# A change to a kernel

A Trainium2 kernel in raw Bass. Each change is traced through the code before it is run; then its result is given, and at the end why.

## The inputs

From the reference program:

~~~python
D_MODEL = 1024
BATCH = 1
SEQ = 256
DEPTH = 2
CHUNK = 64
HG_HEADS = 4
HG_DK = 128
HG_W = HG_HEADS * HG_DK
RET_HEADS = 4
RET_DK = 128
RET_DV = 256
RET_QK = RET_HEADS * RET_DK
RET_V = RET_HEADS * RET_DV
ML_HEADS = 4
ML_DK = 128
ML_DV = 256
ML_QK = ML_HEADS * ML_DK
ML_V = ML_HEADS * ML_DV
CONV_W = 4
D_FF = 4 * D_MODEL
EPS = 1e-6
GATE_CAP = 15.0
ROPE_BASE = 10000.0
N_EVEN = (DEPTH + 1) // 2
N_ODD = DEPTH // 2
EVEN_IN = 4 * HG_W + 2 * RET_QK + 2 * RET_V
EVEN_OUT = HG_W + RET_V
ODD_IN = 2 * ML_QK + 2 * ML_V + 2 * ML_HEADS
DEPTH_2 = 1
DN_HEADS = 4
DN_HEAD_DIM = 128
DN_WIDTH = DN_HEADS * DN_HEAD_DIM
DN_CONV = 4
DN_CHUNK = 64
MB_HEADS = 8
MB_HEAD_DIM = 64
MB_WIDTH = MB_HEADS * MB_HEAD_DIM
MB_BLOCK = 256
MB_TOPK = 3
MB_QCHUNK = 32
N_BRANCH = 2
IN_COLS = 4 * DN_WIDTH + 2 * DN_HEADS + 4 * MB_WIDTH + N_BRANCH * D_MODEL
NORM_EPS = 1e-6
_drawn_inputs = setup_inputs
def setup_inputs(seed=0):
    out = dict(first_inputs(seed))
    for name, value in second_inputs(seed + 1).items():
        if name != "x":
            out[name + "_2"] = value
    return out
def setup_inputs(seed=0):
    import zlib
    import numpy as np
    out = dict(_drawn_inputs(seed))
    spreads = {}
    factors = {'hg_lower_bound': 2.918,
     'od_conv_b': 7.428,
     'g_pre_2': 8.0,
     'g_post_2': 8.0,
     'a_log_2': 5.963,
     'dn_norm_g_2': 8.0}
    for name, (base, spread) in spreads.items():
        noise = np.random.default_rng([zlib.crc32(name.encode()), seed]).standard_normal(out[name].shape)
        drawn = base * np.exp(spread * noise) if base else spread * noise
        out[name] = jnp.asarray(drawn.astype(out[name].dtype))
    for name, factor in factors.items():
        out[name] = (out[name] * factor).astype(out[name].dtype)
    return out
~~~

## The kernel

This version passes the check below. Parts that the changes do not touch are left out, as marked.

~~~python
from contextlib import ExitStack
import numpy as np
import concourse.bass as bass
import concourse.mybir as mybir
from concourse.alu_op_type import AluOpType as ALU
F32 = mybir.dt.float32
F32R = mybir.dt.float32r
BF16 = mybir.dt.bfloat16
ACT = mybir.ActivationFunctionType
AX = mybir.AxisListType.X
P = 128
T = 256
# ... lines 13 to 23 left out
def plan_tiles():
    tiles = []
    def feature_major(name, w, c0):
        for i in range(2):
            tiles.append((name, "A", w, c0 + 256 * i, 0))
    def token_major(name, w, c0):
        for i in range(2):
            tiles.append((name, "B", w, c0, 512 * i))
    def rows(name, w, r0, n):
        for i in range(n // 256):
            tiles.append((name, "C", w, r0 + 256 * i, 0))
    for i, name in enumerate(["hf", "hq", "hi", "rq", "rk", "rv0", "rv1", "hg", "rg0", "rg1"]):
        c0 = {"hf": 512, "hq": 0, "hi": 1024, "hg": 1536}.get(name, 2048 + 512 * (i - 3))
        if name.startswith("rv"):
            c0 = 3072 + 512 * int(name[2])
        if name.startswith("rg"):
            c0 = 4096 + 512 * int(name[2])
        (feature_major if name in ("hf", "hq", "rq", "rk") else token_major)(name, "ev_w_in", c0)
    rows("ev_out", "ev_w_out", 0, 1536)
    def mlp(l):
        feature_major(f"up{l}_0", f"mlp_w1_{l}", 0)
        for i in range(8):
            if i < 7:
                feature_major(f"up{l}_{i + 1}", f"mlp_w1_{l}", 512 * (i + 1))
            if i < 6:
                j = 3 * l + i // 2
                tiles.append((f"ada{j}", "B", "w_ada", 512 * j, 512 * (i % 2)))
            rows(f"down{l}_{i}", f"mlp_w2_{l}", 512 * i, 512)
    mlp(0)
    for i, name in enumerate(["mq", "mk", "mv0", "mv1", "mo0", "mo1"]):
        (feature_major if i < 2 else token_major)(name, "od_w_in", 512 * i)
    rows("od_out", "od_w_out", 0, 1024)
    mlp(1)
    feature_major("dk", "w_in", 512)
    feature_major("dq", "w_in", 0)
    token_major("dz", "w_in", 1536)
    feature_major("dv", "w_in", 1024)
    feature_major("bq", "w_in", 2056)
    feature_major("bk", "w_in", 2056 + 512)
    token_major("bv", "w_in", 2056 + 1024)
    token_major("bz", "w_in", 2056 + 1536)
    for i in range(2):
        token_major(f"gd{i}", "w_in", 4104 + 512 * i)
    rows("dn_out", "w_proj_dn", 0, 512)
    for i in range(2):
        token_major(f"gm{i}", "w_in", 4104 + 1024 + 512 * i)
    rows("mb_out", "w_proj_mb", 0, 512)
    rows("out", "w_out", 0, 1024)
    return tiles
TILES = plan_tiles()
FIRST = {}
LAST = {}
ORDINAL = []
for _n, _t in enumerate(TILES):
    FIRST.setdefault(_t[0], _n)
    LAST[_t[0]] = _n + 1
    ORDINAL.append(sum(not t[0].startswith("ada") for t in TILES[:_n]))
ORDINAL.append(sum(not t[0].startswith("ada") for t in TILES))
def is_ada(n):
    return TILES[n][0].startswith("ada")
def past(name, left):
    n = LAST[name]
    while left and n < len(TILES):
        left -= not is_ada(n)
        n += 1
    return n
def ada_summed(l, i):
    j = 3 * l + i // 2
    return f"ada{j}" if i % 2 == 1 and i < 6 and j < 4 else None
def plan_lin():
    g = ["*n0a", "*n0b", "hf", "hq", "hi", "rq", "rk", "rv0", "rv1", "hg", "rg0", "rg1", "*y0a", "*y0b", "*y0c"]
    def mlp(l):
        out = [f"n{l}c0", f"n{l}c1"]
        for i in range(8):
            if i < 7:
                out.append(f"up{l}_{i + 1}")
            if i == 0:
                out.append(f"*up{l}_0")
            if ada_summed(l, i):
                out.append("*" + ada_summed(l, i))
        return out
    g += mlp(0)
    g += ["n1a0", "n1a1", "*mrowg", "*mq", "mk", "mv0", "mv1", "*mrow", "mo0", "*mden", "mo1", "*y1a", "*y1b"]
    g += mlp(1)
    g += ["n2a0", "n2a1", "*drowg", "*dk", "dq", "*dkn", "dz", "dv", "*dqn", "*dbeta", "*drow", "*dkt", "bq",
          "*deg", "*dvt", "bk", "bv", "bz", "gd0", "*gate", "gd1", "*dyt", "*bt0", "*bt1", "*bt2",
          "gm0", "*by", "gm1", "*byt", "*y2a", "*y2b"]
    return g
_LIN = plan_lin()
LIN = {name.lstrip("*"): n for n, name in enumerate(_LIN)}
SPECIAL = {name[1:]: n for n, name in enumerate([g for g in _LIN if g[0] == "*"])}
def level_masks():
    s, t = np.arange(P)[:, None], np.arange(P)[None, :]
    out = [s == t]
    for m in LEVELS:
        out.append((s // (2 * m) == t // (2 * m)) & (s % (2 * m) < m) & (t % (2 * m) >= m))
    return np.concatenate(out, 1).astype(np.uint16) * np.uint16(0x3F80)
def constants():
    f = np.float32
    s, t = np.arange(P)[:, None], np.arange(P)[None, :]
    ident = np.eye(P, dtype=f)
    ones = np.ones((P, P), f)
    causal = np.concatenate([(s <= t), np.ones((P, P)), (s <= t)], 1).astype(f)
    below = np.where(t <= s, 0.0, NEG)
    block = np.concatenate([below, np.zeros((P, P)), below], 1).astype(f)
    reset = np.broadcast_to(np.arange(T) % CHUNK != 0, (P, T)).astype(f)
    table = {"ident": ident, "ones": ones, "causal": causal, "block": block, "reset": reset}
    dk = 128
    w = np.arange(T)[None, :] - np.arange(P)[:, None]
    decay = [np.where(w >= 0, np.exp(np.log1p(-2.0 ** (-5 - h)) * np.maximum(w, 0)) * dk ** -0.5, 0.0) for h in range(H)]
    half = dk // 2
    freq = f(10000.0) ** (-np.arange(half, dtype=f) / f(half))
    ang = (np.arange(T, dtype=f)[None, :] * freq[:, None]).astype(f).astype(np.float64)
    cos, sin = np.cos(ang), np.sin(ang)
    even = {"decay": np.concatenate(decay, 1), "cos": np.concatenate([np.tile(cos, (2, 2))], 1),
            "sin": np.concatenate([np.tile(-sin, (1, 2)), np.tile(sin, (1, 2))], 0)}
    return table, {k: v.astype(f) for k, v in even.items()}
def offsets(table):
    at, out = 0, {}
    for k, v in table.items():
        out[k] = (at, at + v.shape[1])
        at += v.shape[1]
    return out, at
_C, _CE = constants()
C_AT, C_W = offsets(_C)
CE_AT, CE_W = offsets(_CE)
COLS = [("n0g", 8), ("n0m", 8), ("n1g", 8), ("n1m", 8), ("gpre", 8), ("hlb", 12), ("hgn", 1), ("retn", 2), ("mln", 2),
        ("dnn", 1), ("convw", 32), ("convb", 8), ("convd", 48), ("bshift", 8), ("bscale", 8), ("c", 8),
        ("wg1", 64), ("wg2", 64), ("gateb", 2), ("alog", 1), ("dtb", 1)]
COL = {}
_at = 0
for _k, _w in COLS:
    COL[_k] = _at
    _at += _w
NCOL = _at
ROWS = ["n0post", "n0mpost", "n1post", "n1mpost", "bgate", "gpost"]
O_AT = dict(q=0, k=1024, v=2048, og=4096, w=6144, pt=7680, rows=9216, junk=13568, pre=15616, y=0)
S_AT = dict(k=0, q=1024, v=2048, bq=3072, qg=4096, vb=5120, D=6144, at=7168, X=8192, Y=9216, Pm=10240, am=11264,
            qk=13312, z=14336, rows=15360,
            pre=10240,
            sqk=9216, sqq=8192, dia=6144, beta=8192,
            kbg=4608, ke=16640, v0=8192, v1=8704, S=10240, wt=10752,
            bk=1024, bv=2048, bz=0, grow=15360, sig_gd0=7168, sig_gd1=6144,
            ydn=11264, s=8192, pt=11264, ymb=7168, mix=4096, sig_gm0=8192, sig_gm1=9216)
ARENA = 17920
E_AT = dict(qs=0, k=1024, b=2048, D=3072, Z0=4096, Z1=5120, scd=6144, sco=7168, vhg=7680, rq=8704, rk=9728,
            ghg=10752, rv=11776, gret=13824, even=15872, y=0, pt=3072, junk=4608)
LEAD = dict(xs=8192, bias=4096, z=11264, diag=17408, r=17664)
SUMS = ["ev_out", "down0_7", "od_out", "down1_7", "out"]
def build(nc, weights, cols, rows, const, const_even, masks, x_in, out, stop=None):
    with ExitStack() as ctx:
        def sb(name, shape, dt=F32):
            return ctx.enter_context(nc.sbuf_tensor(name, shape, dt))
        def sem(name):
            return ctx.enter_context(nc.semaphore(name))
        raw_at = -(-nc.sbuf_base // 32) * 32
        raw = sb("raw", [P, RAW, TILE])
        w_lo = nc.alloc_sbuf_tensor_at("w_lo", [P, RAW, TILE], F32R, offset=raw_at)
        w_hi = sb("w_hi", [P, SPLIT, TILE], F32R)
        x = sb("x", [P, TT, D])
        h_hi = sb("h_hi", [P, 12, T], F32R)
        h_lo = sb("h_lo", [P, 12, T], F32R)
        f_hi = sb("f_hi", [P, 2, 4, T], F32R)
        f_lo = sb("f_lo", [P, 2, 4, T], F32R)
        rowbuf = sb("rowbuf", [P, D])
        ada_acc = sb("ada_acc", [P, 2, 512])
        colbuf = sb("colbuf", [P, NCOL])
        cst = sb("cst", [P, C_W])
# ... lines 192 to 196 left out
        acc = ctx.enter_context(nc.psum_tensor("acc", [P, 2048], F32))
# ... lines 198 to 213 left out
        acc_done = sem("acc_done")
# ... lines 215 to 221 left out
        dve_step = sem("dve_step")
        ss_ready = sem("ss_ready")
# ... lines 224 to 296 left out
            def after(s, n=1):
                seen[s.name] = seen.get(s.name, 0) + n
                eng.wait_ge(s, seen[s.name])
# ... lines 300 to 311 left out
        def accumulated(eng, name, t, c):
            if t == 0 or c == 0:
                eng.wait_ge(acc_done, 3 * SUMS.index(name) + 2 * t + c + 1)
            else:
                eng.wait_ge(tile_used, ORDINAL[LAST[name]])
# ... lines 317 to 367 left out
        def _(pe):
# ... lines 369 to 392 left out
            def project_token_major(name, halves=(0, 1), token_tiles=(0, 1)):
                if 0 in halves:
                    open_pair(name)
                for i in halves:
                    hi, lo = split_tile(FIRST[name] + i)
                    for t in token_tiles:
                        for k in range(4):
                            h = [part[:, t * P:(t + 1) * P] for part in chunk(4 * i + k)]
                            mm = passes(pair(name)[:, t * 512:(t + 1) * 512], *h,
                                        hi[:, k * 512:(k + 1) * 512], lo[:, k * 512:(k + 1) * 512],
                                        i == 0 and k == 0, i == 1 and k == 3)
                    if 1 in token_tiles:
                        mm.then_inc(tile_used, 1)
# ... lines 406 to 581 left out
            project_token_major("hi")
# ... lines 583 to 587 left out
            project_token_major("rv0")
            level_scores(3)
            project_token_major("rv1")
            level_scores(4)
            project_token_major("hg")
            level_scores(5)
            project_token_major("rg0")
# ... lines 595 to 603 left out
            project_token_major("rg1", (0,))
# ... lines 605 to 620 left out
            project_token_major("rg1", (1,))
# ... lines 622 to 631 left out
                open_pair(name)
                after(wg_ready)
                for k in range(DC):
                    mm = passes(pair(name)[:, 0:T], wg_hi[:, k, :], wg_lo[:, k, :], *chunk(k), k == 0, k == DC - 1)
                mm.then_inc(lin_special, 1)
            def row(i, base=O_AT["rows"]):
                return arena[0:H, base + i * T:base + (i + 1) * T]
            def to_columns(which, base=O_AT["rows"]):
                for i, w in enumerate(which):
                    for t in range(TT):
                        at = (i * TT + t) * H
                        mm = pe.transpose(acc[:, at:at + H], row(w, base)[:, t * P:(t + 1) * P], ident[0:H, 0:H])
                mm.then_inc(cols_done, 1)
            def to_all_partitions(name, w, t0=0, n=T, base=O_AT["rows"]):
                open_pair(name)
                for h in range(H):
                    sel = ident[0:H, h:h + 1].to_broadcast([H, P])
                    mm = pe.matmul(pair(name)[:, h * n:(h + 1) * n], sel, row(w, base)[:, t0:t0 + n], start=True, stop=True)
                mm.then_inc(lin_special, 1)
            lead("mq", ("n1a0", "n1a1"), 1)
            gate_rows("mrowg")
            broadcast_r()
            lead_turned("mq")
            project_feature_major("mk")
            project_token_major("mv0")
            project_token_major("mv1", (0,))
            after(rows_ready)
            after(r_ready)
            to_columns((7, 9))
            project_token_major("mv1", (1,))
            to_all_partitions("mrow", 8)
            after(silu_ready, 2)
            after(cols_read)
            for h in range(H):
                k, q = (arena[:, O_AT[n] + h * T:O_AT[n] + (h + 1) * T] for n in "kq")
                pe.matmul(acc[:, h * 512:h * 512 + T], k[:, 0:P], q, start=True, stop=True)
                mm = pe.matmul(acc[:, h * 512 + T:h * 512 + T + P], k[:, P:T], q[:, P:T], start=True, stop=True)
            mm.then_inc(sc_done, 1)
            project_token_major("mo0")
            after(pt_ready)
            read_out(pe, "mv0")
            read_out(pe, "mv1")
            pt = causal_pt(O_AT["pt"])
            head_outputs(acc, 256, pt, lambda h, s: arena[:, O_AT["v"] + s * 1024 + h * 256:O_AT["v"] + s * 1024 + (h + 1) * 256])\
                .then_inc(o_done, 1)
            open_pair("mden")
            for t in range(TT):
                for h in range(H):
                    for s in range(t + 1):
                        mm = pe.matmul(pair("mden")[:, t * H + h:t * H + h + 1], pt(h, s, t), ones[:, 0:1], start=(s == 0), stop=(s == t))
            mm.then_inc(lin_special, 1)
            project_token_major("mo1", (0,))
            after(o_used)
            def y_odd(c, t):
                return arena[:, t * D + c * P:t * D + (c + 1) * P]
            transposes(["y1a"], y_odd)
            project_token_major("mo1", (1,))
            def last_heads():
                after(o_used)
                transposes(["y1b"], y_odd, 4)
            accumulate_rows("od_out", chunk, True, True, {1: last_heads}, first_turned(("n1c0", "n1c1"), 2))
            mlp(1)
            def at(name, n=P, off=0):
                return arena[:, S_AT[name] + off:S_AT[name] + off + n]
            def srow(i):
                return row(i, S_AT["rows"])
            def fill(name, half):
                (project_feature_major if name in ("dk", "dq", "dv", "bq", "bk") else project_token_major)(name, (half,))
            def sum_squares(src):
                after(l2_sq)
                for i in range(8):
                    mm = pe.matmul(acc[:, i:i + 1], at(src, P, i * P), ones[:, 0:1], start=True, stop=True)
                mm.then_inc(cols_done, 1)
            def inverse_lengths(name):
                open_pair(name)
                after(diag_ready)
                for i in range(8):
                    mm = pe.matmul(pair(name)[:, i * P:(i + 1) * P], ones, at("dia", P, i * P), start=True, stop=True)
                mm.then_inc(lin_special, 1)
            lead("dk", ("n2a0", "n2a1"), 3, True)
            gate_rows("drowg")
            lead_turned("dk")
            fill("dq", 0)
            sum_squares("sqk")
            fill("dq", 1)
            inverse_lengths("dkn")
            project_token_major("dz")
            fill("dv", 0)
            after(cols_read)
            sum_squares("sqq")
            fill("dv", 1)
            inverse_lengths("dqn")
            after(erow_ready)
            after(cols_read)
            to_columns((7, 8, 4, 3, 0), S_AT["rows"])
            to_all_partitions("dbeta", 0, base=S_AT["rows"])
            to_all_partitions("drow", 7, base=S_AT["rows"])
            after(cols_read)
            after(l2_done, 2)
            for i in range(8):
                k = at("k", P, i * P)
                pe.matmul(acc[:, i * P:(i + 1) * P], k, k, start=True, stop=True)
                mm = pe.matmul(acc[:, 1024 + i * P:1024 + (i + 1) * P], k, at("q", P, i * P), start=True, stop=True)
            mm.then_inc(sc_done, 1)
            def head_transposes(name, src):
                open_pair(name)
                for t in range(TT):
                    for h in range(H):
                        i = t * H + h
                        mm = pe.transpose(pair(name)[:, i * P:(i + 1) * P], at(src, P, h * T + t * P), ident)
                mm.then_inc(lin_special, 1)
            head_transposes("dkt", "k")
            fill("bq", 0)
            to_all_partitions("deg", 3, P, P, base=S_AT["rows"])
            fill("bq", 1)
            after(silu_ready, 3)
            head_transposes("dvt", "v")
            fillers = [(n, i) for n in ("bk", "bv", "bz", "gd0") for i in range(2)]
            fill(*fillers[0])
            after(at_ready)
            after(inv_ready)
            for i in range(8):
                mm = pe.transpose(acc[:, i * P:(i + 1) * P], at("Y", P, i * P), ident)
            mm.then_inc(p_done, 1)
            fill(*fillers[1])
            for l in range(2, 8):
                after(am_ready)
                for half in range(2):
                    if l > 2 or half == 0:
                        after(inv_ready)
                    for i in range(4 * half, 4 * half + 4):
                        mm = pe.matmul(acc[:, i * P:(i + 1) * P], at("am", P, (l % 2) * 1024 + i * P), at("X", P, i * P),
                                       start=True, stop=True)
                mm.then_inc(p_done, 1)
                fill(*fillers[l])
                after(p_copied)
                for half in range(2):
                    four = range(4 * half, 4 * half + 4)
                    if l < 7:
                        for i in four:
                            pe.matmul(acc[:, 1024 + i * P:1024 + (i + 1) * P], at("Y", P, i * P), at("Pm", P, i * P),
                                      start=True, stop=True)
                    for i in four:
                        mm = pe.matmul(acc[:, i * P:(i + 1) * P], at("Pm", P, i * P), at("Y", P, i * P), start=True, stop=True)
                    mm.then_inc(lv_done, 1)
            open_pair("gate")
            for i in range(2):
                mm = pe.matmul(pair("gate")[:, i * 512:(i + 1) * 512], ones, ada_acc[:, i, :], start=True, stop=True)
            mm.then_inc(lin_special, 1)
            after(inv_ready, 2)
            after(kbg_ready)
            read_out(pe, "dvt")
            for h in range(H):
                pe.matmul(acc[:, h * P:(h + 1) * P], at("Y", P, h * T), at("vb", P, h * P), start=True, stop=True)
                mm = pe.matmul(acc[:, 512 + h * P:512 + (h + 1) * P], at("kbg", P, h * P), at("Y", P, h * T + P), start=True, stop=True)
            mm.then_inc(u_done, 1)
            after(v_ready)
            for h in range(H):
                mm = pe.matmul(acc[:, 1024 + h * P:1024 + (h + 1) * P], at("ke", P, h * P), at("v0", P, h * P), start=True, stop=True)
            mm.then_inc(s_done, 1)
            after(wt_ready, 2)
            for h in range(H):
                o = acc[:, 1536 + h * P:1536 + (h + 1) * P]
                pe.matmul(o, at("Y", P, h * T + P), at("vb", P, (H + h) * P), start=True, stop=False)
                mm = pe.matmul(o, at("wt", P, h * P), at("S", P, h * P), start=False, stop=True)
            mm.then_inc(u_done, 1)
            after(qg_ready)
            after(v_ready)
            for h in range(H):
                pe.matmul(acc[:, h * P:(h + 1) * P], at("qk", P, h * T), at("v0", P, h * P), start=True, stop=True)
# ... lines 802 to 805 left out
            fill("gd1", 0)
# ... lines 807 to 809 left out
            read_out(pe, "bq")
            read_out(pe, "bk")
            for g in range(2):
                if g == 1:
                    project_token_major("gd1", (1,), (0,))
                    after(bs_ready)
                for i in range(4):
                    h = 4 * g + i
                    p0 = 64 * (h % 2)
                    q, k = (arena[p0:p0 + 64, S_AT[n] + (h // 2) * T:S_AT[n] + (h // 2 + 1) * T] for n in ("bq", "bk"))
# ... lines 820 to 822 left out
            project_token_major("gd1", (1,), (1,))
# ... lines 824 to 832 left out
            fill("gm0", 0)
# ... lines 834 to 843 left out
            fill("gm0", 1)
            fill("gm1", 0)
# ... lines 846 to 848 left out
            fill("gm1", 1)
# ... lines 850 to 871 left out
        def _(act):
# ... lines 873 to 895 left out
            def tile_root(t):
                after(ms_ready)
                act.activation(stat[:, 32 + t:33 + t], stat[:, 16 + t:17 + t], ACT.Sqrt, scale=1.0 / D).then_inc(sd_ready, 1)
            def squares(src, t, c):
                at = 4096 + t * D + c * 512
                act.activation(arena[:, at:at + 512], src, ACT.Square, accum_out=stat[:, 2 * t + c:2 * t + c + 1]).then_inc(ss_ready, 1)
            def sum_squares(name, t, c):
                accumulated(act, name, t, c)
                squares(acc[:, t * D + c * 512:t * D + (c + 1) * 512], t, c)
            def last_residual(name):
                split_until(LAST[name] + 2)
                for t in range(TT):
                    for c in range(2):
                        sum_squares(name, t, c)
                    tile_root(t)
            def boundary(name, names, gain, bias=None):
# ... lines 912 to 930 left out
                tile_root(0)
                if bias is None:
# ... lines 933 to 936 left out
                    tile_root(1)
# ... lines 938 to 943 left out
                else:
# ... lines 945 to 950 left out
                    tile_root(1)
# ... lines 952 to 980 left out
            def head_squares(width, junk):
# ... lines 982 to 984 left out
                ins.then_inc(ss_ready, 1)
# ... lines 986 to 1010 left out
            for t in range(TT):
# ... lines 1012 to 1014 left out
                tile_root(t)
# ... lines 1016 to 1087 left out
            def row(i, base=O_AT["rows"]):
# ... lines 1089 to 1112 left out
            act.activation(row(0), row(0), ACT.Tanh, scale=1 / 15.0, bias=stat[0:H, 60:61])
            act.activation(row(1), row(1), ACT.Tanh, scale=1 / 15.0, bias=stat[0:H, 61:62]).then_inc(tanh_done, 1)
# ... lines 1115 to 1118 left out
            act.activation(row(3), row(2), ACT.Exp, scale=-1.0).then_inc(exp_ready, 1)
# ... lines 1120 to 1141 left out
            boundary("down1_7", ("n2a0", "n2a1"), lambda k: ada_col[:, 8 + k:9 + k], lambda k: ada_col[:, k:k + 1])
            def at(name, n=1024, off=0):
                return arena[:, S_AT[name] + off:S_AT[name] + off + n]
            def srow(i):
                return row(i, S_AT["rows"])
# ... lines 1147 to 1149 left out
            lead_out("dk", 0, ACT.Copy, False)
            ahead("dk")
            lead_out("dk", 1, ACT.Copy, False)
            filled(act, "drowg")
            act.activation(srow(0), pair("drowg")[0:H, 0:T], ACT.Sigmoid)
            act.activation(srow(1), pair("drowg")[32:32 + H, 0:T], ACT.Identity, bias=col("dtb", 0, 1, H)).then_inc(freed("drowg"), 1)
            copy_out("dk", at("pre"))
# ... lines 1157 to 1159 left out
            split_until(LAST["dk"] + 4)
            root_lengths()
            copy_out("dq", at("pre", 1024, 1024))
            split_until(LAST["dq"] + 4)
# ... lines 1164 to 1169 left out
            copy_out("dz", at("z"), ACT.Silu)
# ... lines 1171 to 1175 left out
            split_until(LAST["dz"] + 4)
            copy_out("dv", at("pre", 1024, 2048))
            filled(act, "dbeta")
            act.copy(at("beta"), pair("dbeta")[:, :]).then_inc(freed("dbeta"), 1)
# ... lines 1180 to 1186 left out
            split_until(LAST["dv"] + 4)
            act.wait_ge(v_conv, 3)
            silu(S_AT["v"])
            copy_out("bq", at("bq"))
# ... lines 1191 to 1195 left out
            split_until(LAST["bq"] + 4)
# ... lines 1197 to 1199 left out
            for l in range(2, 8):
                split_until(LAST["bq"] + 3 + l)
# ... lines 1202 to 1236 left out
        def _(dve):
# ... lines 1238 to 1271 left out
            def root(n, width):
                after(ss_ready)
# ... lines 1274 to 1276 left out
            def after_squares(t):
                after(ss_ready)
                dve.tensor_scalar(stat[:, 16 + t:17 + t], stat[:, 2 * t:2 * t + 1], stat[:, 2 * t + 1:2 * t + 2], EPS * D,
                                  ALU.add, ALU.add).then_inc(ms_ready, 1)
            def root_of(t):
                after(sd_ready)
                link(dve.reciprocal(stat[:, 8 + t:9 + t], stat[:, 32 + t:33 + t]))
            def tile_root(t, meanwhile=lambda: None):
                after_squares(t)
                meanwhile()
                root_of(t)
            def scales_in(t):
                after(ss_ready)
                tile_root(t)
                dve.tensor_scalar(arena[:, t * P:(t + 1) * P], ident, stat[:, 8 + t:9 + t], None, ALU.mult).then_inc(xn_ready, 1)
            def to_h(names, gain, bias=None, dst=(h_hi, h_lo), first=0):
                for i, name in enumerate(names):
                    for c in range(4):
                        if c % 2 == 0:
                            after(ht_hi)
                        k = first + 4 * i + c
                        src = pair(name)[:, c * T:(c + 1) * T]
                        hi = dst[0][:, k, :].bitcast(F32)
                        lo = dst[1][:, k, :]
                        if bias is None:
                            ins = dve.scalar_tensor_tensor(lo, src, gain(k), hi, ALU.mult, ALU.subtract)
                        else:
                            tmp = arena[:, 4096 + k * T:4096 + (k + 1) * T]
                            link(dve.tensor_scalar(tmp, src, gain(k), bias(k), ALU.mult, ALU.add))
                            ins = dve.tensor_tensor(lo, tmp, hi, ALU.subtract)
                    ins.then_inc(freed(name), 1)
            def gained(t, c):
                return arena[:, 6144 + t * D + c * 512:6144 + t * D + (c + 1) * 512]
            def row_gain(t, c, row):
                at = t * D + c * 512
                link(dve.tensor_tensor(gained(t, c), acc[:, at:at + 512], row[:, c * 512:(c + 1) * 512], ALU.mult))
            def updated(t):
                for c in range(2):
                    x_half = x[:, t, c * 512:(c + 1) * 512]
                    dve.scalar_tensor_tensor(x_half, gained(t, c), stat[:, 8 + t:9 + t], x_half, ALU.mult, ALU.add).then_inc(x_done, 1)
            def last_residual(name, row):
                split_until(LAST[name] + 2)
                for t in range(TT):
                    after(ss_ready)
                    row_gain(t, 0, row)
                    tile_root(t, lambda: row_gain(t, 1, row))
                    updated(t)
            def boundary(name, names, gain, bias=None):
                row = rowbuf[:, :]
                def x_mean(t):
                    after(xx_ready, 2)
                    dve.tensor_scalar(stat[:, 18 + t:19 + t], stat[:, 4 + 2 * t:5 + 2 * t], stat[:, 5 + 2 * t:6 + 2 * t], EPS * D,
                                      ALU.add, ALU.add).then_inc(ms_ready, 1)
                def x_scale(t):
                    after(sd_ready)
                    r = stat[:, 10 + t:11 + t]
                    dve.reciprocal(r, stat[:, 34 + t:35 + t]).then_inc(r_done, 1)
                    after(r_done)
                    if bias is None:
                        at = LEAD["diag"] + t * P
                        ins = dve.tensor_scalar(arena[:, at:at + P], ident, r, None, ALU.mult)
                        if t == 1:
                            ins.then_inc(rd_ready, 1)
                    else:
                        at = LEAD["xs"] + t * D
                        dve.tensor_scalar(arena[:, at:at + D], x[:, t, :], r, None, ALU.mult).then_inc(xn_ready, 1)
                def h_part(t, b):
                    after(ht_hi)
                    ks = range(4 * b, 4 * b + 4)
                    def of(part, k):
                        return part[:, k, t * P:(t + 1) * P]
                    def src(k):
                        return pair(names[t])[:, k * P:(k + 1) * P]
                    def tmp(k):
                        at = LEAD["bias"] + t * D + k * P
                        return arena[:, at:at + P]
                    if bias is not None:
                        for k in ks:
                            ins = dve.tensor_scalar(tmp(k), src(k), gain(k), bias(k), ALU.mult, ALU.add)
                        link(ins)
                    for k in ks:
                        if bias is None:
                            ins = dve.scalar_tensor_tensor(of(h_lo, k), src(k), gain(k), of(h_hi, k).bitcast(F32), ALU.mult, ALU.subtract)
                        else:
                            ins = dve.tensor_tensor(of(h_lo, k), tmp(k), of(h_hi, k).bitcast(F32), ALU.subtract)
                    ins.then_inc(ht_ready if b == 0 else freed(names[t]), 1)
                split_until(past(name, 2))
                after(s_row, 16)
                after(ss_ready)
                row_gain(0, 0, row)
                tile_root(0, lambda: row_gain(0, 1, row))
                updated(0)
                if bias is None:
                    after(ss_ready)
                    row_gain(1, 0, row)
                    h_part(0, 0)
                    h_part(0, 1)
                    tile_root(1, lambda: row_gain(1, 1, row))
                    updated(1)
                    h_part(1, 0)
                    h_part(1, 1)
                    split_until(past(name, 3))
                    for t in range(TT):
                        x_mean(t)
                        x_scale(t)
                else:
                    x_mean(0)
                    after(ss_ready)
                    row_gain(1, 0, row)
                    x_scale(0)
                    h_part(0, 0)
                    after_squares(1)
                    row_gain(1, 1, row)
                    h_part(0, 1)
                    root_of(1)
                    updated(1)
                    x_mean(1)
                    x_scale(1)
                    h_part(1, 0)
                    h_part(1, 1)
                    split_until(past(name, 3))
            dve.wait_ge(s_small, 32)
            for t in range(TT):
                scales_in(t)
            split_until(1)
            to_h(["n0a", "n0b"], lambda k: col("n0g", k))
            def gate_weights(name):
                if name == "wg1":
                    eight = ident.rearrange("p (o m) -> p o m", o=1).to_broadcast([P, DC, P])
                    link(dve.tensor_scalar(wg_lo, eight, 0.0, None, ALU.mult))
                    dve.tensor_scalar(wg_hi, eight, 0.0, None, ALU.mult).then_inc(zero_ready, 1)
                after(wg_hi_ready)
                w = col(name, 0, 64).rearrange("p (k g h) -> p k g h", g=2, h=H)
                for g in range(2):
                    own = slice(32 * g, 32 * g + H)
                    ins = dve.tensor_tensor(wg_lo[:, :, own], w[:, :, g, :], wg_hi[:, :, own].bitcast(F32), ALU.subtract)
                ins.then_inc(wg_ready, 1)
            hl = col("hlb", 0, 12).rearrange("p (r h) -> p r h", r=3)
            link(dve.tensor_tensor(stat[:, 84:88], hl[:, 0, :], hl[:, 1, :], ALU.max))
            link(dve.tensor_tensor(stat[:, 84:88], stat[:, 84:88], hl[:, 2, :], ALU.max))
            for r in range(3):
                ins = dve.tensor_tensor(stat[:, 60 + 4 * r:64 + 4 * r], hl[:, r, :], stat[:, 84:88], ALU.subtract)
            ins.then_inc(diff_ready, 1)
            after(decay_ready)
            link(dve.tensor_tensor(stat[:, 84:88], stat[:, 72:76], stat[:, 76:80], ALU.add))
            link(dve.tensor_tensor(stat[:, 84:88], stat[:, 84:88], stat[:, 80:84], ALU.add))
            link(dve.reciprocal(stat[:, 84:88], stat[:, 84:88]))
            link(dve.tensor_tensor(stat[:, 84:88], stat[:, 72:76], stat[:, 84:88], ALU.mult))
            link(dve.tensor_scalar(stat[:, 60:64], stat[:, 84:88], -1.0, 1.0, ALU.mult, ALU.add))
            ahead("hf")
            dve.wait_ge(freed("hf"), LIN["hf"] // 2 + 1)
            for h in range(H):
                ins = dve.tensor_scalar(ev("Z0", T, h * T), ev("Z0", T, h * T), stat[:, 60 + h:61 + h], stat[:, 84 + h:85 + h],
                                        ALU.mult, ALU.add)
            ins.then_inc(f_gate_ready, 1)
            dve.wait_ge(f_gate_ready, 1)
            dve.tensor_scalar(ev("k"), ev("Z0"), -1.0, 1.0, ALU.mult, ALU.add).then_inc(z_ready, 1)
            link(dve.memset(ev("scd"), 0.0))
            dve.wait_ge(s_const, 16)
            ahead("hq")
            after(logf_ready)
            for h in range(H):
                ins = dve.tensor_tensor_scan(ev("b", T, h * T), const_of("reset"), ev("D", T, h * T), 0.0, ALU.mult, ALU.add)
            link(ins)
            def diffs(l):
                m = (LEVELS + [128])[l - 1]
                if m < 64:
                    n = 1024 // (2 * m)
                    b = ev("b").rearrange("p (n a m) -> p n a m", a=2, m=m)
                    d = ev("D").rearrange("p (n a m) -> p n a m", a=2, m=m)
                    edge = b[:, :, 0, m - 1:m].to_broadcast([P, n, m])
                    dve.tensor_tensor(d[:, :, 1, :], b[:, :, 1, :], edge, ALU.subtract)
                    dve.tensor_tensor(d[:, :, 0, :], edge, b[:, :, 0, :], ALU.subtract).then_inc(diff_ready, 1)
                    return
                b = ev("b").rearrange("p (h c m) -> p h c m", c=4, m=64)
                d = ev("D").rearrange("p (h c m) -> p h c m", c=4, m=64)
                def end(c):
                    return b[:, :, c, 63:64].to_broadcast([P, H, 64])
                if m == 64:
                    for c in (0, 2):
                        dve.tensor_tensor(d[:, :, c, :], end(c), b[:, :, c, :], ALU.subtract)
                        ins = dve.tensor_copy(d[:, :, c + 1, :], b[:, :, c + 1, :])
                else:
                    link(dve.tensor_tensor(d[:, :, 0, :], end(0), b[:, :, 0, :], ALU.subtract))
                    dve.tensor_tensor(d[:, :, 0, :], d[:, :, 0, :], end(1), ALU.add)
                    dve.tensor_tensor(d[:, :, 1, :], end(1), b[:, :, 1, :], ALU.subtract)
                    dve.tensor_copy(d[:, :, 2, :], b[:, :, 2, :])
                    ins = dve.tensor_tensor(d[:, :, 3, :], b[:, :, 3, :], end(2), ALU.add)
                ins.then_inc(diff_ready, 1)
            def scaled(l):
                after(decay_ready)
                m = (LEVELS + [128])[l - 1]
                if l >= 3:
                    dve.wait_ge(level_done, l - 1)
                z, q, k, d = (ev(n).rearrange("p (n a m) -> p n a m", a=2, m=m) for n in (f"Z{l % 2}", "qs", "k", "D"))
                dve.tensor_tensor(z[:, :, 1, :], d[:, :, 1, :], q[:, :, 1, :], ALU.mult)
# ... lines 1473 to 1602 left out
            def row(i, base=O_AT["rows"]):
# ... lines 1604 to 1636 left out
            dve.tensor_tensor(row(0), pair("mrowg")[0:H, 0:T], arena[0:H, LEAD["r"]:LEAD["r"] + T], ALU.mult)
            dve.tensor_tensor(row(1), pair("mrowg")[32:32 + H, 0:T], arena[32:32 + H, LEAD["r"]:LEAD["r"] + T],
# ... lines 1639 to 1642 left out
            link(dve.tensor_scalar(row(1), row(1), -15.0, None, ALU.mult))
            log1p_exp(row(1), row(2), row(3), row(4), row(5), row(6))
            split_until(LAST["mk"] + 4)
            link(dve.tensor_scalar(row(6), row(6), -1.0, None, ALU.mult))
            link(dve.memset(row(10), 1.0))
            link(dve.tensor_tensor_scan(row(11), row(10), row(6), 0.0, ALU.mult, ALU.add))
            link(dve.scalar_tensor_tensor(row(7), row(0), 15.0, row(11), ALU.mult, ALU.subtract))
            link(dve.tensor_tensor_scan(row(8), row(10), row(7), 0.0, ALU.mult, ALU.max))
            link(dve.tensor_tensor(row(9), row(11), row(8), ALU.add))
            dve.tensor_scalar(row(9), row(9), -1.0, None, ALU.mult).then_inc(rows_ready, 1)
# ... lines 1653 to 1688 left out
            after(ss_ready)
# ... lines 1690 to 1712 left out
            boundary("down1_7", ("n2a0", "n2a1"), lambda k: ada_col[:, 8 + k:9 + k], lambda k: ada_col[:, k:k + 1])
            def at(name, n=1024, off=0):
                return arena[:, S_AT[name] + off:S_AT[name] + off + n]
            def srow(i):
                return row(i, S_AT["rows"])
            ahead("dk")
            conv("dk", S_AT["pre"], S_AT["k"], "convd", 4)
            split_until(LAST["dk"] + 4)
# ... lines 1721 to 1737 left out
            ahead("dq")
            conv("dq", S_AT["pre"] + 1024, S_AT["q"], "convd", 0)
            normalised("dkn", "k", 1.0)
            split_until(LAST["dq"] + 4)
            read_out(dve, "drowg")
            log1p_exp(srow(1), srow(2), srow(3), srow(4), srow(5), srow(6))
            ahead("dz")
# ... lines 1745 to 1757 left out
            split_until(LAST["dz"] + 4)
            ahead("dv")
# ... lines 1760 to 1763 left out
            normalised("dqn", "q", 128 ** -0.5)
            filled(dve, "drow")
            for h in range(H):
                for t in range(TT):
                    for a in range(2):
                        c = h * T + t * P + a * 64
                        j = 96 + (a * TT + t) * H + h
                        ins = dve.tensor_scalar(at("D", 64, c), pair("drow")[:, c:c + 64], stat[:, j:j + 1], 0.0, ALU.subtract, ALU.min)
            ins.then_inc(freed("drow"), 1)
            read_out(dve, "drow")
            dve.engine_nop().then_inc(w_diff_ready, 1)
            filled(dve, "dkt")
            for h in range(H):
                i = H + h
                dve.tensor_scalar(at("kbg", P, h * P), pair("dkt")[:, i * P:(i + 1) * P], stat[:, 136 + h:137 + h], None, ALU.mult)
                ins = dve.tensor_scalar(at("ke", P, h * P), pair("dkt")[:, h * P:(h + 1) * P], stat[:, 112 + h:113 + h], None, ALU.mult)
            ins.then_inc(freed("dkt"), 1)
            read_out(dve, "dkt")
            dve.engine_nop().then_inc(kbg_ready, 1)
            split_until(LAST["dv"] + 4)
# ... lines 1784 to 1792 left out
            read_out(dve, "dbeta")
# ... lines 1794 to 1801 left out
            ahead("bq")
            split_until(LAST["bq"] + 4)
            for l in range(2, 8):
                split_until(LAST["bq"] + 3 + l)
# ... lines 1806 to 1931 left out
~~~

## The check

Each version is built for the chip and then run in the instruction-level simulator with its race detector on. The run must end, and the outputs must be finite and agree with the reference within bounds. A version can fail by a data race, a semaphore race, a deadlock, NaN or inf, wrong values, a read of memory that it has not written, or a refusal by the build. The simulator fills memory that was never written with NaN and refuses most reads of bytes that still belong to an earlier tile. The race detector takes semaphore waits and drains, with what follows from them, as order. Queue order serves between TensorE's matmuls and transposes, except in the row-tile case below; on another engine it does not order a compute instruction's write after an earlier compute instruction's read, whatever the distance. It also counts as data races, when nothing orders them, two engines on one PSUM bank and 32-partition quadrant, reads included; two matmuls from different row tiles of one tiling mode into one bank and quadrant; and two Pool instructions in which different Q7 cores both read or both write the same 16 partitions, the cores being counted from each operand's start partition. A wait on an engine's compute instruction covers its earlier compute instructions. Most reads of SBUF or PSUM bytes last written under another tensor's name are refused, padding included.

## Change 1, to the kernel above

~~~diff
--- before.py
+++ after.py
@@ -1360,18 +1360,23 @@
                         else:
                             ins = dve.tensor_tensor(of(h_lo, k), tmp(k), of(h_hi, k).bitcast(F32), ALU.subtract)
                     ins.then_inc(ht_ready if b == 0 else freed(names[t]), 1)
+                def gain_of(t, c):
+                    accumulated(dve, name, t, c)
+                    row_gain(t, c, row)
                 split_until(past(name, 2))
                 after(s_row, 16)
+                gain_of(0, 0)
+                gain_of(0, 1)
                 after(ss_ready)
-                row_gain(0, 0, row)
-                tile_root(0, lambda: row_gain(0, 1, row))
+                tile_root(0)
                 updated(0)
                 if bias is None:
-                    after(ss_ready)
-                    row_gain(1, 0, row)
+                    gain_of(1, 0)
                     h_part(0, 0)
                     h_part(0, 1)
-                    tile_root(1, lambda: row_gain(1, 1, row))
+                    gain_of(1, 1)
+                    after(ss_ready)
+                    tile_root(1)
                     updated(1)
                     h_part(1, 0)
                     h_part(1, 1)
@@ -1381,12 +1386,12 @@
                         x_scale(t)
                 else:
                     x_mean(0)
-                    after(ss_ready)
-                    row_gain(1, 0, row)
+                    gain_of(1, 0)
                     x_scale(0)
                     h_part(0, 0)
+                    gain_of(1, 1)
+                    after(ss_ready)
                     after_squares(1)
-                    row_gain(1, 1, row)
                     h_part(0, 1)
                     root_of(1)
                     updated(1)
~~~

### Trace

1. The diff, hunk by hunk. All of it lies in the VectorE `boundary`.
- Hunk 1, top: adds `gain_of(t, c)`, which is `accumulated(dve, name, t, c)` followed by `row_gain(t, c, row)`. It waits on `acc_done` or `tile_used`, reads PSUM `acc[:, t*D + c*512 : +512]` and `rowbuf`, and writes `gained(t, c)` in `arena`.
- Hunk 1, tile 0: `gain_of(0, 0)` and `gain_of(0, 1)` now stand before the first `after(ss_ready)`; `tile_root(0)` loses its `meanwhile`.
- Hunk 1, `bias is None`: `gain_of(1, 0)` loses the `after(ss_ready)` in front of it; `gain_of(1, 1)` stands before both `ss_ready` waits of tile 1.
- Hunk 2, bias branch: the same move for `gain_of(1, 0)` and `gain_of(1, 1)`, with `after(ss_ready)` put just before `after_squares(1)`.

2. Banks. `acc` is `[P, 2048]` fp32, and `x` is `[P, TT, D]` with D = 1024 and two token tiles. `row_gain` reads `at = t * D + c * 512`, 512 columns wide, over all 128 partitions. The Trainium skill, PSUM — Partial Sum Buffer, gives a bank as 512 fp32 values, so the pieces are:
- (0,0): columns 0 to 512, first bank of `acc`
- (0,1): 512 to 1024, second
- (1,0): 1024 to 1536, third
- (1,1): 1536 to 2048, fourth

ScalarE's `sum_squares(name, t, c)` reads `acc[:, t * D + c * 512:t * D + (c + 1) * 512]`. That is the same range and the same bank for each (t, c), on all four quadrants.

3. Count of `ss_ready` waits. Does the change unbalance `after`? Before, each tile had one explicit `after(ss_ready)` and one inside `after_squares`, four per boundary. After the change, tile 0 has `after(ss_ready)` and `tile_root(0)`, which calls `after_squares(0)`. Tile 1 has `after(ss_ready)` and `tile_root(1)`, or `after_squares(1)` directly in the bias branch. That is four again, so `seen["ss_ready"]` ends each boundary at the old value and later waits keep their thresholds. With base n, the waits run n+1, n+2, n+3, n+4 in both versions.

4. What those waits ordered before. `squares` ends in `.then_inc(ss_ready, 1)` on the activation that reads the bank. In the passing code:
- wait n+1, then `row_gain(0, 0, row)`: after ScalarE's read of bank (0,0)
- wait n+2 in `after_squares(0)`, then `row_gain(0, 1, row)` as `meanwhile`
- wait n+3, then `row_gain(1, 0, row)`
- wait n+4, then `row_gain(1, 1, row)`

Each VectorE read of a bank came after the increment of the matching ScalarE read. The wait did two jobs: it passed on TensorE's completion through ScalarE's `accumulated`, and it kept the two readers apart.

5. The first job after the change. Is the bank complete when VectorE reads it? `accumulated` waits for `acc_done >= 3 * SUMS.index(name) + 2 * t + c + 1` when `t == 0 or c == 0`. For "ev_out" (index 0) that is 1, 2, 3 for (0,0), (0,1), (1,0). For "od_out" (index 2) it is 7, 8, 9, and for "down1_7" (index 3) it is 10, 11, 12. Piece (1,1) waits for `tile_used >= ORDINAL[LAST[name]]`. These are absolute thresholds, the same that ScalarE uses in `sum_squares`. The increments of `acc_done` are in lines left out. On the printed lines, the write before the read is covered by the new wait.

6. The second job. Does anything order VectorE's read of bank (0,0) against ScalarE's read of it? The lines of ScalarE's `boundary` that call the squares are left out (912 to 930). Its printed `tile_root(0)` follows them and waits on `ms_ready`, which VectorE raises in `after_squares(0)` from `stat[:, 0:1]` and `stat[:, 1:2]`. Only `squares(src, 0, c)` is printed as writing those, and `sum_squares` is the printed route from `acc` to it. The sums scale `gained` in `updated`, so they are sums over the `acc` piece.

VectorE before `gain_of(0, 0)` runs `split_until(past(name, 2))`, `after(s_row, 16)` and `wait_ge(acc_done, 3*i + 1)`. `s_row` steps by 16, a DMA count. `acc_done` reports the accumulation, not ScalarE's read. `split_until` is not printed; it is called with a weight-tile index. No printed wait names ScalarE's `squares`, whose only increment is `ss_ready`, and that wait now comes after both reads.

The other direction: ScalarE's `sum_squares` waits only in `accumulated(act, name, t, c)`. `row_gain` signals through `link`, which is not printed, and no printed ScalarE line waits on it.

So both engines are released by the same `acc_done` value and read the same bank and quadrants with no order between them. The Trainium skill, PSUM — Partial Sum Buffer, states that a ScalarE read with a VectorE read on one bank and quadrant raises the collision error, and that colliding readers mostly get wrong data. The check counts two engines on one bank and quadrant as a data race, reads included. This is a bank conflict on columns 0 to 512.

7. Second piece. `gain_of(0, 1)` waits for `acc_done >= 3*i + 2` and reads columns 512 to 1024, still before wait n+1. ScalarE's read of that bank is released by the same value. The conflict repeats there.

8. Tile 1. At `gain_of(1, 0)` VectorE has seen n+2, which covers ScalarE's reads of (0,0) and (0,1) only. ScalarE's read of (1,0) raises n+3, not yet awaited. In the bias branch `x_mean(0)` adds `after(xx_ready, 2)`; whether ScalarE raises it after its squares of (1,0) lies in unprinted lines. At `gain_of(1, 1)` the `ss_ready` count seen is still n+2. `h_part(0, b)` waits on `ht_hi`, whose place on the producing queue is not printed, so these two pieces stay open. Steps 6 and 7 do not depend on them.

9. Deadlock. Can the new waits close a cycle? The passing code already needed `acc_done >= 3*i + 1` at this point, through wait n+1. The new wait for `3*i + 2` comes earlier than before only by one `row_gain`, on which TensorE's second piece did not depend on any printed line. In the `bias is None` branch `gain_of(1, 1)` sits after `h_part(0, 1)`, where wait n+4 stood. In the bias branch it moves no earlier than the old `after_squares(1)`, which implied the same `tile_used` value. Each new threshold was already implied at nearly the same place, so no cycle forms.

10. SBUF side. `gained(t, c)` spans `arena` 6144 to 8192. ScalarE's `squares` writes 4096 + t*1024 + c*512, ending at 6144, so the ranges are disjoint. `updated` reads `gained` after the `link` in `row_gain`. `rowbuf` is read after `after(s_row, 16)`, unchanged. The earlier users of 6144 to 8192 were covered through `acc_done` by way of ScalarE; the direct wait keeps that part, and anything that only ScalarE's own history covered is in unprinted lines. Operands and shapes are unchanged, with one PSUM input per instruction, and no space is added.

11. Weighing. Counts balance, no hang is found, and the build has nothing new to refuse. The fault met first is step 6: at the first boundary, VectorE's `row_gain(0, 0, row)` and ScalarE's `squares` on the first bank of `acc` are unordered on every schedule, since the only semaphore joining them moved behind the read. Wrong values on hardware would be a consequence of it. The remaining doubt is an unprinted wait inside `split_until` or ScalarE's `boundary` that happens to order them. The forecast is a data race, a PSUM bank conflict between two readers.

Verdict before the run: it fails with a data race (chance of passing: 5 in 100).

### Result

The version failed with a data race.

~~~text
PsumBankConflict: PSUM bank conflict (core 0): Activation READ(acc) and the earlier DVE READ(acc) both use PSUM bank 4, partitions 0-31, and nothing orders them: the earlier instruction is DVE instruction #154 and engine Activation is only synchronized with DVE instructions through #151.
Prior Instruction I-7394 : DVE TensorTensor wait:S[acc_done]>=1 out=[dt.float32@arena_set+6144:[[17920, 128], [1, 512]]] in=[dt.float32@acc_set:[[2048, 128], [1, 512]], dt.float32@rowbuf_set:[[1024, 128], [1, 512]]] op=AluOpType.mult  update:S[dve_step]++1
Current Instruction I-6307 : ACT Activation wait:S[acc_done]>=1 out=[dt.float32@arena_set+4096:[[17920, 128], [1, 512]], dt.float32@stat_set:[[160, 128], [1, 1]]] in=[dt.float32@acc_set:[[2048, 128], [1, 512]], 0, 1, 0] func=ActivationFunctionType.Square  update:S[ss_ready]++1
~~~

## Why change 1 failed

Another version passed the same check. Against the failing version:

~~~diff
--- before.py
+++ after.py
@@ -105,7 +105,7 @@
     g += mlp(0)
     g += ["n1a0", "n1a1", "*mrowg", "*mq", "mk", "mv0", "mv1", "*mrow", "mo0", "*mden", "mo1", "*y1a", "*y1b"]
     g += mlp(1)
-    g += ["n2a0", "n2a1", "*drowg", "*dk", "dq", "*dkn", "dz", "dv", "*dqn", "*dbeta", "*drow", "*dkt", "bq",
+    g += ["n2a0", "n2a1", "*drowg", "*dk", "dq", "dz", "*dkn", "dv", "*dqn", "*dbeta", "*drow", "*dkt", "bq",
           "*deg", "*dvt", "bk", "bv", "bz", "gd0", "*gate", "gd1", "*dyt", "*bt0", "*bt1", "*bt2",
           "gm0", "*by", "gm1", "*byt", "*y2a", "*y2b"]
     return g
@@ -712,10 +712,11 @@
             gate_rows("drowg")
             lead_turned("dk")
             fill("dq", 0)
+            fill("dq", 1)
             sum_squares("sqk")
-            fill("dq", 1)
+            fill("dz", 0)
             inverse_lengths("dkn")
-            project_token_major("dz")
+            fill("dz", 1)
             fill("dv", 0)
             after(cols_read)
             sum_squares("sqq")
@@ -1360,23 +1361,18 @@
                         else:
                             ins = dve.tensor_tensor(of(h_lo, k), tmp(k), of(h_hi, k).bitcast(F32), ALU.subtract)
                     ins.then_inc(ht_ready if b == 0 else freed(names[t]), 1)
-                def gain_of(t, c):
-                    accumulated(dve, name, t, c)
-                    row_gain(t, c, row)
                 split_until(past(name, 2))
                 after(s_row, 16)
-                gain_of(0, 0)
-                gain_of(0, 1)
                 after(ss_ready)
-                tile_root(0)
+                row_gain(0, 0, row)
+                tile_root(0, lambda: row_gain(0, 1, row))
                 updated(0)
                 if bias is None:
-                    gain_of(1, 0)
+                    after(ss_ready)
+                    row_gain(1, 0, row)
                     h_part(0, 0)
                     h_part(0, 1)
-                    gain_of(1, 1)
-                    after(ss_ready)
-                    tile_root(1)
+                    tile_root(1, lambda: row_gain(1, 1, row))
                     updated(1)
                     h_part(1, 0)
                     h_part(1, 1)
@@ -1386,12 +1382,12 @@
                         x_scale(t)
                 else:
                     x_mean(0)
-                    gain_of(1, 0)
+                    after(ss_ready)
+                    row_gain(1, 0, row)
                     x_scale(0)
                     h_part(0, 0)
-                    gain_of(1, 1)
-                    after(ss_ready)
                     after_squares(1)
+                    row_gain(1, 1, row)
                     h_part(0, 1)
                     root_of(1)
                     updated(1)
~~~

The change moved `after(ss_ready)` behind VectorE's reads of `acc` and put `accumulated(dve, name, t, c)` in front of them. For "ev_out" (index 0 in `SUMS`), t = 0 and c = 0, that wait is `acc_done >= 3*0 + 2*0 + 0 + 1 = 1`. ScalarE's `sum_squares` waits for the same value.

The message shows this pair. I-7394 is `row_gain(0, 0, row)`, writing `arena` at 6144. I-6307 is `squares`, writing at 4096. Both wait on `acc_done>=1` and read the first 512 columns of `acc`, bank 4. I-7394 increments only `dve_step`; it is DVE instruction #154, and Activation is synchronized only through #151.

The rule comes from the Trainium skill, PSUM — Partial Sum Buffer, and the message agrees: two engines must not use one bank and quadrant at once, reads included. In the passing kernel `after(ss_ready)` held `row_gain(0, 0, row)` until the Square had completed.

The passing version removes `gain_of` and restores `after(ss_ready)` before `row_gain(0, 0, row)` and `row_gain(1, 0, row)`, with the c = 1 reads behind `after_squares`. Its other hunks move only `dkn` in `plan_lin` and TensorE's `dq`, `sqk`, `dkn` and `dz` work after `mlp(1)`; they touch neither of these reads. The restored wait gives real order, so it is a cure.

A chip would likely be harmed (not run): by that page, overlapping reads end in status 1004 and mostly return wrong data, and here one semaphore value releases both.

The trace in hindsight. Step 6 decided it: both readers released by one `acc_done` value, with `ss_ready` moved behind the read.

Step 9 is false in "comes earlier than before only by one `row_gain`". The old second `ss_ready` wait, which implied `3*i + 2`, also followed `row_gain(0, 0, row)`, so the shift is zero.

Steps 4, 5, 6, 8 and 9 rested on left-out lines. The message settles step 11's doubt: no unprinted wait orders the pair, and `link` increments `dve_step`. The conflict of step 7 and the open pieces of step 8 were not reported; the passing version puts each of those reads behind its `ss_ready` wait again.

To carry over. When a wait on another engine's semaphore in front of a PSUM read is replaced by a direct wait on the producer, check whether that other engine reads the same bank and quadrant. The old wait may also have been what kept the two readers apart.
